# A change to a kernel

A Trainium2 kernel in raw Bass. Each change is traced through the code before it is run; then its result is given, and at the end why.

## The inputs

From the reference program:

~~~python
D_MODEL = 1024
BATCH = 1
SEQ = 512
DEPTH = 2
P_DIM = 256
D_FF = 2816
ML_HEADS = 4
ML_QK_DIM = 64
ML_V_DIM = 128
ML_CHUNK = 64
SW_Q_HEADS = 8
SW_KV_HEADS = 2
SW_HEAD_DIM = 64
WINDOW = 128
REL_BUCKETS = 32
REL_MAX_DIST = 128
EPS = 1e-6
ML_QK_W = ML_HEADS * ML_QK_DIM
ML_V_W = ML_HEADS * ML_V_DIM
SW_Q_W = SW_Q_HEADS * SW_HEAD_DIM
SW_KV_W = SW_KV_HEADS * SW_HEAD_DIM
SPLITS = (ML_QK_W, ML_QK_W, ML_V_W, ML_V_W, ML_HEADS, ML_HEADS, SW_Q_W, SW_KV_W, SW_KV_W, D_MODEL, D_MODEL)
D_IN = 2 * ML_QK_W + 2 * ML_V_W + 2 * ML_HEADS + SW_Q_W + 2 * SW_KV_W + 2 * D_MODEL
CHUNK = 128
D_MIX = D_MODEL
GMLP_HEADS = 4
GMLP_HEAD_DIM = 64
GMLP_W = GMLP_HEADS * GMLP_HEAD_DIM
SSD_HEADS = 6
SSD_HEAD_DIM = 64
SSD_W = SSD_HEADS * SSD_HEAD_DIM
SSD_GROUPS = 2
SSD_STATE = 64
SSD_CONV = 4
SSD_XBC = SSD_W + 2 * SSD_GROUPS * SSD_STATE
MLA_HEADS = 6
MLA_NOPE = 64
MLA_ROPE = 32
MLA_V = 64
MLA_W = MLA_HEADS * MLA_V
MLA_Q_RANK = 384
MLA_KV_RANK = 256
ROPE_BASE = 10000.0
def setup_inputs(seed=0):
    out = dict(first_inputs(seed))
    for name, value in second_inputs(seed + 1).items():
        if name != "x":
            out[name + "_2"] = value
    return out
def setup_inputs(seed=0):
    import zlib
    import numpy as np
    out = dict(_drawn_inputs(seed))
    spreads = {}
    factors = {'b_igate': 64.0,
     'q_norm': 6.9,
     'k_norm': 5.016,
     'sinks': 8.0,
     'ple_norm': 3.348,
     'norm_mix_g_2': 3.145,
     'gmlp_v_norm_g_2': 8.0,
     'gmlp_b_s_2': 8.0,
     'ssd_conv_b_2': 3.773,
     'ssd_norm_g_2': 18.49,
     'mla_q_norm_g_2': 8.0,
     'mla_kv_norm_g_2': 8.0,
     'norm_mlp_g_2': 2.956,
     'final_norm_g_2': 7.833,
     'ssd_d_2': 8.0}
    for name, (base, spread) in spreads.items():
        noise = np.random.default_rng([zlib.crc32(name.encode()), seed]).standard_normal(out[name].shape)
        drawn = base * np.exp(spread * noise) if base else spread * noise
        out[name] = __import__('jax').numpy.asarray(drawn.astype(out[name].dtype))
    for name, factor in factors.items():
        out[name] = (out[name] * factor).astype(out[name].dtype)
    return out
~~~

## The kernel

This version passes the check below. Parts that the changes do not touch are left out, as marked.

~~~python
from contextlib import ExitStack
import concourse.bass as bass
from concourse import mybir
F32 = mybir.dt.float32
F32R = mybir.dt.float32r
BF16 = mybir.dt.bfloat16
ALU = mybir.AluOpType
ACT = mybir.ActivationFunctionType
AX = mybir.AxisListType
P = 128
S = 512
D = 1024
KT = D // P
NT = S // P
EPS = 1e-6
NEG = -1e30
D_FF = 2816
FT = D_FF // P
# ... lines 19 to 34 left out
CQ_COL = 1542
# ... lines 36 to 38 left out
SPLIT_SLOTS = 4
TILE_BANKS = 4
AHEAD = SPLIT_SLOTS - 1
SLAB = 1024
B1_SLABS, B1_TILES = 192, 180
B2_SLABS, B2_TILES = 96, 88
S_FFN1, S_IN, S_GATE, S_A, S_B, S_OUT, S_FFN2, S_PLE = 0, 66, 84, 100, 104, 108, 116, 182
T_FFN1, T_IN, T_GATE, T_A, T_B, T_OUT, T_FFN2, T_PLE = 0, 52, 70, 86, 94, 102, 110, 162
S2_IN, S2_QB, S2_KVB, S2_OUT, S2_MLP = 0, 18, 21, 24, 32
# ... lines 48 to 51 left out
Q_MIX, Q_MLP, Q_CQ, Q_CKV, Q_SSD, Q_GV, Q_CB, Q_CW, R2 = 0, 8, 16, 19, 21, 24, 26, 31, 51
# ... lines 53 to 57 left out
class Block1:
    base_slab, slabs, base_tile, tiles = 0, B1_SLABS, 0, B1_TILES
    norms, base_norm = 4, 0
class Block2:
    base_slab, slabs = 2 * B1_SLABS, B2_SLABS
    base_tile, tiles = 2 * B1_TILES, B2_TILES
    norms, base_norm = 2, 8
class Last:
    norms, base_norm = 0, 12
def at(layer, per_layer, const, i=None, step=0):
    e = const if layer is None else layer * per_layer + const
    return e if i is None else e + i * step
def program(nc, a):
    ctx = ExitStack()
    with ctx:
        cursor = [16512]
        def place(name, shape, dt=F32, offset=None):
            size = 2 if dt == BF16 else 4
            for n in shape[1:]:
                size *= n
            if offset is None:
                offset = cursor[0]
                cursor[0] += (size + 31) // 32 * 32
            return nc.alloc_sbuf_tensor_at(name, shape, dt, offset=offset)
        def sem(name):
            return ctx.enter_context(nc.semaphore(name))
        par2 = place("par2", [P, R2])
        p2 = place("p2", [P, 2 * R2 + KT])
        first_gains = place("first_gains", [P, 5 * KT])
        small = place("small", [P, 64])
        g_first = small[:, 48:48 + KT]
# ... lines 89 to 96 left out
        x_sb = place("x_sb", [P, KT, S])
        xh = place("xh", [P, KT, S], F32R)
        xl = place("xl", [P, KT, S], F32R)
        raw = [place(f"raw{n}", [P, SLAB]) for n in range(RAW_SLOTS)]
        wh = [place(f"wh{n}", [P, SLAB], F32R) for n in range(SPLIT_SLOTS)]
# ... lines 102 to 107 stand in the diff
        const = place("const", [P, CONSTS])
        ones = place("ones", [P, P])
        union = cursor[0]
        gate_h = place("gate_h", [P, KT, 8], F32R)
        gate_l = place("gate_l", [P, KT, 8], F32R)
# ... lines 113 to 115 left out
        a_col = place("a_col", [P, NT, SSD_H], offset=union + 1024)
        dt_col = place("dt_col", [P, NT, SSD_H], offset=union + 1024 + 96)
        c_col = place("c_col", [P, NT, ML_H])
        assert cursor[0] <= 63 * 2048 and union + 1280 <= cursor[0]
# ... lines 120 to 125 stand in the diff
        def at_kb(name, kb, shape, dt=F32):
            return place(name, shape, dt, offset=region + int(kb * 1024))
        hh = at_kb("hh", 0, [P, FT, S], F32R)
        hl = at_kb("hl", 44, [P, FT, S], F32R)
# ... lines 130 to 153 left out
        ml_rows += [at_kb(f"ml_row{4 + n}", 58 + 2 * n, [ML_H, S]) for n in range(5)]
        qk_sq = at_kb("qk_sq", 58, [P, 5, S])
        lg = at_kb("lg", 68, [P, 2, SW_G, 2 * P])
        pt_sb = at_kb("pt_sb", 76, [P, 2, SW_G, P])
# ... lines 158 to 166 stand in the diff
        conv = at_kb("conv", 36, [P, 5, S])
        xs_tok = at_kb("xs_tok", 46, [P, NT, 384])
        v_tok = at_kb("v_tok", 81, [P, NT, MLA_H, 65])
        o_tok = at_kb("o_tok", 46, [P, NT, 384])
# ... lines 171 to 196 left out
        bank = [ctx.enter_context(nc.psum_tensor(f"bank{n}", [P, S], F32)) for n in range(4)]
        mb = ctx.enter_context(nc.psum_tensor("mb", [P, 4, S], F32))
        B4, B5, B6, B7 = (mb[:, n, :] for n in range(4))
        scratch = nc.dram_tensor("toeplitz_rows", [SW_H, P, TOEP], F32, kind="Internal").ap()
        names = """split_done slab_used hi_ready tile_ready tile_evacuated setup_first setup_const setup_rows setup_rel
            setup_read setup_t setup_copied rel_psum toep_row toep_out toep_in consts_ready
            x_final sq_ready ss_ready ss_psum inv_var rstd_ready xl_ready
            silu_done hidden_ready gate_landed gate_split gates_psum gate_pre log1p ml_rows_done emt_done
            v_turned v_copied c_turned c_copied bc_ready bc_copied w_ready sc_ready p_ready pv_done abs_done
            head_done num_sq ml_ss ml_inv ml_rs ml_bc ml_bc_read mo_done ha_rounded ha_ready
            qk_squared qk_ss qk_inv qk_rs qk_bc qk_bc_read qk_normed kk_psum kk_copied
            lg_ready lg_read mx_ready ex_ready pn_ready pt_ready pt_copied o_ready o_done
            sig_done mixed_ready p_landed p_turned pt_split sg_done kr_landed
            gelu_done gv_squared gv_ss gv_inv gv_rs gv_normed gv_turned gv_copied ws_landed ws_turned ws_copied
            gm_psum gm_done conv_done conv_silu z_silu xs_turned xs_copied
            dt_pre dt_log dt_rows_done dcol_turned dcol_copied cb_ready cb_copied abc_ready abc_copied sw_ready
            sp_ready y_psum y_done y_squared y_ss y_inv y_rs y_bc y_bc_read y_scaled y_rounded ssd_done
            c_squared c_ss c_inv c_rs c_bc c_scaled c_split rope_landed small_landed acc_made rk_psum rot_done
            key_rows al_ready am_ready ae_ready at_ready at_copied ao_ready ao_scaled ot_ready ao_done
            fin_y fin_turned fin_copied stored""".split()
        sm = {n: sem(n) for n in names}
        x_landed = [sem(f"x_landed{t}") for t in range(NT)]
        q_landed = [sem(f"q_landed{n}") for n in range(RAW_SLOTS)]
        raw_landed = [sem(f"raw_landed{n}") for n in range(RAW_SLOTS)]
        s = type("Sems", (), sm)
        def tiles_out(B, L, t, i=None, step=0):
            return at(L, B.tiles, B.base_tile + t + 1 + TILE_BANKS, i, step)
        def tiles_in(B, L, t, i=None, step=0):
            return at(L, B.tiles, B.base_tile + t + 1, i, step)
        def norm_no(B, L, k):
            return at(L, B.norms, B.base_norm + k + 1)
# ... lines 228 to 231 left out
        def _(sp):
            def load(B, L, n, view, src, i=None, step=0):
                need = sp.lower_val(at(L, B.slabs, B.base_slab + n + 1, i, step))
                sp.dma_start(view(raw[n % RAW_SLOTS]), src).wait_op(s.split_done, need, "sem-ge")\
                  .then_inc(raw_landed[n % RAW_SLOTS], 16)
            def as3(kt, c):
                return lambda r: r[:, 0:kt * c].rearrange("p (k c) -> p k c", k=kt)
            def cols(w, L, c0, width, i=None, step=0):
                c = c0 if i is None else i * step + c0
                sl = slice(c0, c0 + width) if i is None else bass.ds(c, width)
                return w[bass.ds(L, 1), :, sl].rearrange("l (k p) c -> p (l k) c", p=P)
            def rows2c(w, L, r0, c0, i=None, step=0):
                sl = slice(r0, r0 + 2 * P) if i is None else bass.ds(i * step + r0, 2 * P)
                return w[bass.ds(L, 1), sl, c0:c0 + S].rearrange("l (k p) c -> p (l k) c", p=P)
# ... lines 246 to 252 stand in the diff
                            load(Block1, L, n + 2 * f + part, as3(KT, P),
                                 cols(wi, L, part * D_FF + f * P, P, i, 2 * P), i, 4)
                for half in range(2):
                    n0 = n + 2 * FT + half * (FT // 2)
# ... lines 257 to 262 stand in the diff
                ffn(L, a["ffn1_wi"], a["ffn1_wo"], S_FFN1)
                sp.wait_ge(s.toep_out, 16)
                need = sp.lower_val(tiles_out(Block1, L, T_FFN1 + 43))
                sp.dma_start(bias[:], bass.AP(scratch.tensor, P - 1, [[TOEP - 1, P], [P * TOEP, SW_H], [1, 2 * P]]))\
                  .wait_op(s.tile_evacuated, need, "sem-ge").then_inc(s.toep_in, 16)
                with nc.allow_non_contiguous_dma("eight columns and parameters of a few bytes"):
                    need = sp.lower_val(L + 1)
                    sp.dma_start(gate_raw[:], cols(a["w_in"], L, GATE_COL, 8)).wait_op(s.gate_split, need, "sem-ge")\
# ... lines 271 to 274 left out
                sp.dma_start(sinks_now[:], a["sinks"][bass.ds(L, 1), :].to_broadcast([P, SW_H])).then_inc(s.small_landed, 16)
# ... lines 276 to 280 left out
                with sp.Fori(0, 4) as i:
                    for u in range(4):
                        load(Block1, L, S_GATE + u, as3(KT, P), cols(a["w_in"], L, GA_COL + u * P, P, i, 4 * P), i, 4)
                for n, w in ((S_A, "w_a"), (S_B, "w_b")):
                    for u in range(4):
                        load(Block1, L, n + u, as3(4, 2 * P), cols(a[w], L, u * 2 * P, 2 * P))
# ... lines 287 to 302 stand in the diff
                w_in = a["w_in_2"]
                def part(kt, c, c0, c1):
                    return lambda r: r[:, 0:kt * c].rearrange("p (k c) -> p k c", k=kt)[:, :, c0:c1]
                for u, tile in enumerate(ORDER2):
                    if u == 4:
                        need = sp.lower_val(at(L, B.tiles, B.base_tile + TILE_BANKS))
                        sp.dma_start(ws_raw[:], a["gmlp_w_s_2"][bass.ds(L, 1)].rearrange("l h t s -> t (l h) s"))\
                          .wait_op(s.tile_evacuated, need, "sem-ge").then_inc(s.ws_landed, 16)
# ... lines 311 to 320 left out
                    if u == U_DT:
                        with nc.allow_non_contiguous_dma("six columns"):
                            load(B, L, S2_IN + u, part(KT, P, 0, SSD_H), cols(w_in, L, DT_COL, SSD_H))
                            for c, w0, width in ((64, KR_COL, 32), (96, KR_COL + 16, 16), (112, KR_COL, 16)):
                                sp.dma_start(part(KT, P, c, c + width)(raw[(S2_IN + u) % RAW_SLOTS]),
                                             cols(w_in, L, w0, width)).then_inc(s.kr_landed, 16)
                    else:
                        c0 = tile * P if tile < 12 else CQ_COL + (tile - 13) * P
# ... lines 329 to 361 left out
            for t in range(NT):
                sp.wait_ge(s.fin_copied, 2 * t + 2)
                sp.dma_start(a["out"][0, t * P:(t + 1) * P, :], out_tok[:, t, :]).then_inc(s.stored, 16)
            sp.wait_ge(s.stored, 16 * NT)
        @block.gpsimd
        def _(gp):
# ... lines 368 to 371 left out
            gp.sem_inc(s.slab_used, AHEAD)
            gp.sem_inc(s.tile_evacuated, TILE_BANKS)
# ... lines 374 to 384 left out
        def _(pe):
            def take_slab(B, L, n, i=None, step=0):
                pe.wait_ge(s.split_done, at(L, B.slabs, B.base_slab + n + 1 + RAW_SLOTS, i, step))
                return wh[n % SPLIT_SLOTS], wl[n % SPLIT_SLOTS]
            def open_tile(B, L, t, i=None, step=0):
                pe.wait_ge(s.tile_evacuated, at(L, B.tiles, B.base_tile + t + 1, i, step))
                return bank[(B.base_tile + t) % TILE_BANKS]
            def three(out, ah, al, bh, bl, first, last, new=False):
                one = pe.matmul(out, ah, bh, start=first, stop=False)
                if new:
                    one.then_inc(s.slab_used, 1)
                pe.matmul(out, ah, bl, start=False, stop=False)
                return pe.matmul(out, al, bh, start=False, stop=last)
            def unit(B, L, n, t, rh, rl, i=None, step=0, tstep=None, wait_k=None, width=P, kts=KT, c0=0, pitch=P,
                     new=True, inc=1, part_ready=s.xl_ready):
# ... lines 400 to 423 left out
            def first_units(B, L, n, t, k):
                ready = xl_wait(B, L, k)
                for half in range(2):
                    if half:
                        sum_squares(B, L, k)
                    for u in range(4):
                        if not half:
                            take_slab(B, L, n + u)
                            open_tile(B, L, t + u)
                        out = bank[(B.base_tile + t + u) % TILE_BANKS][:]
                        h, l = wh[(n + u) % SPLIT_SLOTS], wl[(n + u) % SPLIT_SLOTS]
                        for kt in range(4 * half, 4 * half + 4):
                            if u == 0:
                                pe.wait_ge(s.xl_ready, ready(kt))
                            c = kt * P
                            last = three(out, h[:, c:c + P], l[:, c:c + P], xh[:, kt, :], xl[:, kt, :], kt == 0,
                                         kt == KT - 1, new=kt == 4 * half and (u > 0) == (half > 0))
                        if half:
                            last.then_inc(s.tile_ready, 1)
            def turn(out, in_, k=P):
                if k == P:
                    return pe.transpose(out, in_, ident)
                return pe.matmul(out, in_, const[0:k, C_IDENT:C_IDENT + k], start=True, stop=True)
            x_banks = [b[:] for b in bank] + [B4, B5, B6, B7]
            pe.wait_ge(s.setup_first, 2 * 16)
            turn(B7[:, 0:KT], rows1[R_FFN1:R_FFN1 + KT, 0, :], KT).then_inc(s.setup_t, 1)
# ... lines 450 to 461 left out
            turn(B4[:, 2 * R1 + 2 * R2:2 * R1 + 2 * R2 + KT], rows3[:], KT).then_inc(s.setup_t, 1)
# ... lines 463 to 467 left out
            def ffn(L, k, n, t, wh_count):
# ... lines 469 to 472 left out
                for half in range(2):
                    n0, t0 = n + 2 * FT + half * (FT // 2), t + 2 * FT + 4 * half
                    def down(q, i=None):
                        take_slab(Block1, L, n0 + q, i, 4)
                        h, l = wh[(n0 + q) % SPLIT_SLOTS], wl[(n0 + q) % SPLIT_SLOTS]
                        if half == 0:
                            pe.wait_ge(s.hidden_ready, at(L, 2 * FT, wh_count + 2 * q + 2, i, 8))
                        for kk_ in range(2):
                            kt = 2 * q + kk_ if i is None else i * 8 + (2 * q + kk_)
                            first, end = i is None and q == 0 and kk_ == 0, q == FT // 2 - 1 and kk_ == 1
                            for d in range(4):
# ... lines 484 to 487 left out
                                last = three(out, h[:, c:c + P], l[:, c:c + P], hh[:, kt, :], hl[:, kt, :], first, end,
                                             new=kk_ == 0 and d == 0)
                                if end:
                                    last.then_inc(s.tile_ready, 1)
                    down(0)
                    with pe.Fori(0, 2) as i:
                        for q in range(1, 5):
# ... lines 495 to 500 stand in the diff
                pe.wait_ge(s.inv_var, norm_no(Block1, L, 1))
                for g, out in ((0, B4), (1, B5)):
                    for k in range(KT):
                        last = three(out[0:ML_H, :], gate_h[:, k, 4 * g:4 * g + 4], gate_l[:, k, 4 * g:4 * g + 4],
                                     xh[:, k, :], xl[:, k, :], k == 0, k == KT - 1)
                last.then_inc(s.gates_psum, 1)
                pe.wait_ge(s.tile_evacuated, tiles_out(Block1, L, T_IN + 11))
# ... lines 508 to 589 left out
            def swa(L):
# ... lines 591 to 624 left out
                def logits(b):
                    n, g = b // SW_KV, b % SW_KV
                    if b:
                        pe.wait_ge(s.lg_read, at(L, 8, b))
# ... lines 629 to 666 left out
            def gated(L):
# ... lines 668 to 670 left out
                    if u == 0:
                        pe.wait_ge(s.o_done, at(L, 8, 8))
                    branch(L, S_B + u, T_B + 2 * u, hbh, hbl)
                for j in range(KT):
# ... lines 675 to 696 stand in the diff
                with pe.Fori(1, 3) as i:
                    for u in range(4):
                        unit(Block1, L, S_IN + u, T_IN + u, xh, xl, i, 4)
                mlstm(L)
# ... lines 701 to 706 left out
            def query_unit(L, h):
                unit(Block2, L, S2_QB + h // 2, T2_QB + h, cqh, cql, kts=3, c0=(h % 2) * P, pitch=2 * P,
                     new=h % 2 == 0)
            def gmlp(L):
# ... lines 711 to 713 left out
                pe.wait_ge(s.inv_var, norm_no(Block2, L, 0))
# ... lines 715 to 926 left out
            with pe.Fori(0, 2) as L:
# ... lines 928 to 934 left out
                for half in range(2):
# ... lines 936 to 941 left out
                    for dh in range(2):
                        n1, t1 = n0 + HALF2 + 8 * dh, t0 + HALF2 + 4 * dh
                        def down(q, i=None):
# ... lines 945 to 949 left out
                            for kk_ in range(2):
                                kt = 2 * q + kk_ if i is None else i * 8 + (2 * q + kk_)
                                first, end = i is None and q == 0 and kk_ == 0, q == 7 and kk_ == 1
                                for d in range(4):
# ... lines 954 to 957 left out
                                    last = three(out, h[:, c:c + P], l[:, c:c + P], hh[:, kt, :], hl[:, kt, :],
                                                 first, end, new=kk_ == 0 and d == 0)
# ... lines 960 to 973 left out
        def _(act):
            def round_hi(B, L, n, i=None, step=0):
                act.wait_ge(raw_landed[n % RAW_SLOTS],
                            at(L, 8 * B.slabs, 8 * (B.base_slab + n - n % 2) + 16, i, 8 * step))
                act.wait_ge(s.slab_used, at(L, B.slabs, B.base_slab + n + 1, i, step))
                if B is Block2 and n == S2_IN + U_DT:
                    act.wait_ge(s.kr_landed, at(L, 3 * 16, 3 * 16))
                if B is Block2 and i is None and S2_QB <= n < S2_OUT:
                    beside = [5 if m < S2_KVB else 1 for m in range(S2_QB, S2_OUT)]
                    k = n - S2_QB
                    act.wait_ge(q_landed[n % RAW_SLOTS], at(L, 16 * sum(beside[k % 2::2]), 16 * sum(beside[k % 2:k + 1:2])))
                act.activation(wh[n % SPLIT_SLOTS][:], raw[n % RAW_SLOTS][:], ACT.Copy).then_inc(s.hi_ready, 1)
            def ahead(B, L, n, count, i=None, step=0):
                for k in range(count):
                    if n + k + AHEAD < B.slabs:
                        round_hi(B, L, n + k + AHEAD, i, step)
            def square_half(B, L, k, half):
                act.wait_ge(s.x_final, half_no(B, L, k, half))
                if half:
                    act.wait_ge(s.ss_ready, half_no(B, L, k, 0))
                act.activation(tmp_all[:], x_sb[:, 4 * half:4 * half + 4, :], ACT.Square).then_inc(s.sq_ready, 1)
            def norm(B, L, k, n):
                if k == 0 and n is not None:
                    ahead(B, L, n, 1)
                square_half(B, L, k, 1)
                if k and n is not None:
                    ahead(B, L, n, 1)
                act.wait_ge(s.inv_var, norm_no(B, L, k))
                act.activation(rstd[:], var[:], ACT.Sqrt).then_inc(s.rstd_ready, 1)
                if n is not None:
                    ahead(B, L, n + 1, 3)
            def ffn(L, k, n, t, silu0):
                norm(Block1, L, k, n)
                def pair(f, i=None):
                    act.wait_ge(s.tile_evacuated, tiles_out(Block1, L, t + 2 * f, i, 4))
                    act.activation(tmp[f % 2][:], tmp[f % 2][:], ACT.Silu).then_inc(s.silu_done, 1)
                pair(0)
                pair(1)
                with act.Fori(1, FT // 2) as i:
                    for f in range(2):
                        round_hi(Block1, L, n + 2 * f + AHEAD, i, 4)
                        pair(f, i)
                        round_hi(Block1, L, n + 2 * f + 1 + AHEAD, i, 4)
                n0 = n + 2 * FT
                with act.Fori(0, 3) as i:
                    ahead(Block1, L, n0, 4, i, 4)
                square_half(Block1, L, k + 1, 0)
                with act.Fori(3, 5) as i:
                    ahead(Block1, L, n0, 4, i, 4)
                ahead(Block1, L, n0 + 20, 2)
            def mlstm(L):
                act.wait_ge(s.tile_evacuated, tiles_out(Block1, L, T_IN + 11))
# ... lines 1026 to 1035 left out
                act.activation(var[0:ML_H, :], ml_rows[7][:], ACT.Exp, scale=-1.0).then_inc(s.emt_done, 1)
# ... lines 1037 to 1061 left out
            def swa(L):
                act.wait_ge(s.tile_evacuated, tiles_out(Block1, L, T_IN + 17))
# ... lines 1064 to 1066 left out
                act.activation(acc[:], acc[:], ACT.Sqrt).then_inc(s.ml_rs, 1)
                act.wait_ge(s.qk_inv, at(L, 1, 1))
                act.activation(var[:], var[:], ACT.Sqrt)
                act.activation(tmp[3][0:32, :], tmp[3][0:32, :], ACT.Sqrt).then_inc(s.qk_rs, 1)
                act.wait_ge(s.ml_bc_read, at(L, ML_H, ML_H))
                act.activation(hah[:], num_sb[:], ACT.Copy).then_inc(s.ha_rounded, 1)
# ... lines 1073 to 1083 left out
            def gates(L, branch):
                act.wait_ge(s.tile_evacuated, tiles_out(Block1, L, T_GATE + 8 * branch + 7))
                for j in range(KT):
                    g = gate[8 * branch + j]
                    act.activation(g[:], g[:], ACT.Sigmoid).then_inc(s.sig_done, 1)
            def gated(L):
                ahead(Block1, L, S_A + 2, 2)
                gates(L, 1)
                ahead(Block1, L, S_B, 4)
                ahead(Block1, L, S_OUT, 5)
# ... lines 1094 to 1106 stand in the diff
            act.dma_start(onehot[:], a["onehot"]).then_inc(s.setup_rel, 16)
            for dst, r0, n, name in ((rows1, R_MIX, 8, "mix_norm"),
                                     (rows1, R_FFN2, 8, "ffn2_norm"), (rows1, R_PLE, 8, "ple_norm"),
                                     (rows2, Q_MIX, 8, "norm_mix_g_2"), (rows2, Q_MLP, 8, "norm_mlp_g_2"),
# ... lines 1111 to 1125 left out
            def copy_x(j):
                act.activation(x_sb[:, j, :], x_banks[j], ACT.Copy).then_inc(s.setup_copied, 1)
# ... lines 1128 to 1137 left out
            round_hi(Block1, None, 2)
            act.drain().then_inc(s.x_final, 1)
            square_half(Block1, None, 0, 0)
            act.wait_ge(s.toep_row, 1)
# ... lines 1142 to 1150 stand in the diff
                mlstm(L)
                swa(L)
                gated(L)
                ffn(L, 2, S_FFN2, T_FFN2, FT)
                ple(L)
            def gmlp(L):
                for u in range(4):
                    act.wait_ge(s.tile_evacuated, tiles_out(Block2, L, T2_IN + u))
# ... lines 1159 to 1164 left out
                act.activation(tmp[1][:], tmp[0][:], ACT.Sqrt).then_inc(s.gv_rs, 1)
                ahead(Block2, L, S2_IN + 6, 4)
            def ssd(L):
# ... lines 1168 to 1192 left out
                act.wait_ge(s.tile_evacuated, tiles_out(Block2, L, T2_IN + U_Z + 2))
                act.activation(proj2[:, 4:7, :], proj2[:, 4:7, :], ACT.Silu).then_inc(s.z_silu, 1)
                for h in range(SSD_H):
                    if h < SSD_H - 1:
                        weights(h + 1)
                    if h == 3:
                        act.wait_ge(s.tile_evacuated, tiles_out(Block2, L, T2_IN + U_C + 4))
                        act.activation(c_sq[:], proj2[:, 13:18, :], ACT.Square).then_inc(s.c_squared, 1)
                    ahead(Block2, L, S2_IN + U_C + 1 + h, 1)
                    if h == 4:
                        act.wait_ge(s.c_inv, at(L, 1, 1))
                        act.activation(tmp[2][:], tmp[2][:], ACT.Sqrt).then_inc(s.c_rs, 1)
                act.wait_ge(s.c_bc, at(L, 1, 1))
                act.activation(var[:], B5, ACT.Copy).then_inc(s.c_scaled, 1)
            def mla(L):
# ... lines 1208 to 1214 left out
                act.activation(tmp[0][:], tmp[0][:], ACT.Sqrt).then_inc(s.y_rs, 1)
# ... lines 1216 to 1219 left out
                for t in range(NT):
                    n = T2_KVB + 3 + t
                    act.wait_ge(s.tile_ready, tiles_in(Block2, L, n))
                    act.activation(v_tok[:, t, :, 0:64],
                                   bank[(Block2.base_tile + n) % TILE_BANKS][:, 0:6 * 64].rearrange("p (h c) -> p h c", h=MLA_H),
                                   ACT.Copy, scale=small[:, 56 + t:57 + t]).then_inc(s.tile_evacuated, 1)
# ... lines 1226 to 1230 left out
                for c in range(NT * MLA_H):
# ... lines 1232 to 1239 left out
                        copied(c - 1)
                    if c == 1:
                        act.wait_ge(s.y_scaled, at(L, 1, 1))
                        act.activation(xh[:, 2:5, :], tmp_all[:, 1:4, :], ACT.Copy).then_inc(s.y_rounded, 1)
# ... lines 1244 to 1259 stand in the diff
                ahead(B, L, B2_SLABS - 8, 2)
                square_half(B, L, B.norms, 0)
                ahead(B, L, B2_SLABS - 6, 6)
            norm(Last, None, 0, None)
        @block.vector
        def _(dve):
            def split(hi, lo, src):
                dve.tensor_copy(hi, src)
                dve.drain()
                return dve.tensor_tensor(lo, src, hi.bitcast(F32), ALU.subtract)
# ... lines 1270 to 1273 left out
            def read_tile(B, L, t, out, scale, i=None, step=0, rows=(0, P), inc=1):
                dve.wait_ge(s.tile_ready, tiles_in(B, L, t, i, step))
                r0, r1 = rows
                return dve.tensor_tensor(out, bank[(B.base_tile + t) % TILE_BANKS][r0:r1, :], scale[r0:r1, :], ALU.mult)\
                          .then_inc(s.tile_evacuated, inc)
            def x_times_gain(j, g):
                x = x_sb[:, j, :]
                dve.tensor_scalar(xh[:, j, :], x, g[:, j:j + 1], None, ALU.mult)
                dve.drain()
                dve.scalar_tensor_tensor(out=xl[:, j, :], in0=x, scalar=g[:, j:j + 1],
                                         in1=xh[:, j, :].bitcast(F32), op0=ALU.mult, op1=ALU.subtract)\
                   .then_inc(s.xl_ready, 1)
            def sum_half(B, L, k, half):
                dve.wait_ge(s.sq_ready, half_no(B, L, k, half))
                last = dve.tensor_reduce((acc, var)[half][:], tmp_all[:].rearrange("p j t -> p t j"), AX.X, ALU.add)
                if half:
                    dve.drain()
                    last = dve.tensor_tensor(acc[:], acc[:], var[:], ALU.add)
                last.then_inc(s.ss_ready, 1)
            def first_half(B, L, k, g):
                dve.drain().then_inc(s.x_final, 1)
                if g is not None:
                    for j in range(4):
                        x_times_gain(j, g)
                sum_half(B, L, k, 0)
            def norm(B, L, k, g):
                dve.drain().then_inc(s.x_final, 1)
                if g is not None:
                    for j in range(4, 6):
                        x_times_gain(j, g)
                sum_half(B, L, k, 1)
                if g is not None:
                    for j in range(6, KT):
                        x_times_gain(j, g)
                dve.wait_ge(s.ss_psum, norm_no(B, L, k))
                invert(var[:], B4, 1.0 / D).then_inc(s.inv_var, 1)
            def scaled_tile(B, L, k, t, out, i=None, step=0, rows=(0, P), inc=1):
                dve.wait_ge(s.rstd_ready, norm_no(B, L, k))
                return read_tile(B, L, t, out, rstd, i, step, rows, inc)
            def add_x(B, L, t, j, scale=1.0, inc=1):
                dve.wait_ge(s.tile_ready, tiles_in(B, L, t))
                dve.scalar_tensor_tensor(out=x_sb[:, j, :], in0=bank[(B.base_tile + t) % TILE_BANKS][:], scalar=scale,
                                         in1=x_sb[:, j, :], op0=ALU.mult, op1=ALU.add).then_inc(s.tile_evacuated, inc)
            dve.wait_ge(s.setup_t, 1)
            dve.tensor_copy(g_first, B7[:, 0:KT]).then_inc(s.setup_read, 1)
# ... lines 1319 to 1331 left out
            def ffn(L, k, g, g_next, t, silu0):
                norm(Block1, L, k, g)
                def pair(f, i=None):
                    gs, us = tmp[f % 2], tmp[2 + f % 2]
                    scaled_tile(Block1, L, k, t + 2 * f, gs[:], i, 4)
                    scaled_tile(Block1, L, k, t + 2 * f + 1, us[:], i, 4)
                    dve.drain()
                    dve.wait_ge(s.silu_done, at(L, 2 * FT, silu0 + f + 1, i, 2))
                    dve.tensor_tensor(us[:], us[:], gs[:], ALU.mult)
                    dve.drain()
                    j = f if i is None else i * 2 + f
                    split(hh[:, j, :], hl[:, j, :], us[:]).then_inc(s.hidden_ready, 1)
# ... lines 1344 to 1349 stand in the diff
                        first_half(Block1, L, k + 1, g_next)
            def mlstm(L):
                fp, ig, e1, e2, fc, cc, mm, mt, lf = ml_rows
# ... lines 1353 to 1358 left out
                for t in range(NT):
                    dve.wait_ge(s.v_turned, at(L, 5, t + 1))
                    dve.tensor_copy(mv_tok[:, t, :], mb[:, 2 + t % 2, :]).then_inc(s.v_copied, 1)
# ... lines 1362 to 1419 left out
            def gate_tile(L, g):
                scaled_tile(Block1, L, 1, T_GATE + g, gate[g][:])
            def a_tile(L, j):
                dve.wait_ge(s.sig_done, at(L, 16, j + 1))
                read_tile(Block1, L, T_A + j, gate[j][:], gate[j])
            def swa(L):
# ... lines 1426 to 1452 left out
                def biased(b):
# ... lines 1454 to 1461 left out
                    last.then_inc(s.lg_read, 1)
# ... lines 1463 to 1501 left out
            def gated(L):
                for j in range(4, KT):
                    a_tile(L, j)
                for j in range(KT):
                    ga, gb = gate[j], gate[KT + j]
                    dve.wait_ge(s.sig_done, at(L, 16, KT + j + 1))
# ... lines 1508 to 1511 left out
                    split(mh[:, j, :], ml[:, j, :], ga[:]).then_inc(s.mixed_ready, 1)
                for j in range(KT):
                    add_x(Block1, L, T_OUT + j, j)
                    if j == 3:
# ... lines 1516 to 1537 stand in the diff
                ffn(L, 0, g_first, par1[:, R_MIX:R_MIX + KT], T_FFN1, 0)
                norm(Block1, L, 1, par1[:, R_MIX:R_MIX + KT])
                dve.wait_ge(s.small_landed, at(L, 3 * 16, 3 * 16))
                dve.wait_ge(s.gate_landed, at(L, 16, 16))
                split(gate_h[:], gate_l[:], gate_raw[:]).then_inc(s.gate_split, 1)
# ... lines 1543 to 1678 left out
            def mla(L):
# ... lines 1680 to 1705 left out
                for i in range(3):
                    t = T2_KVB + i
                    src = bank[(B.base_tile + t) % TILE_BANKS]
                    dve.wait_ge(s.tile_ready, tiles_in(B, L, t))
                    dve.tensor_tensor(k96[0:64, 2 * i, :], src[0:64, :], var[0:64, :], ALU.mult)
                    dve.tensor_tensor(k96[0:64, 2 * i + 1, :], src[64:P, :], var[64:P, :], ALU.mult)\
                       .then_inc(s.tile_evacuated, 1)
# ... lines 1713 to 1742 left out
                def pair_split(i):
                    dve.wait_ge(s.ot_ready, at(L, 3, i + 1))
                    split(xh[:, 5 + i, :], xl[:, 5 + i, :], mb[:, 3, :]).then_inc(s.ao_done, 1)
# ... lines 1746 to 1765 left out
            with dve.Fori(0, 2) as L:
                B = Block2
                dve.tensor_copy(par2[:], p2[:, bass.ds(L * R2, R2)])
                dve.drain()
                norm(B, L, 0, g_first)
                gmlp(L)
                ssd(L)
# ... lines 1773 to 1779 stand in the diff
                    with dve.Fori(0, HALF2 // 4) as i:
                        for f in range(4):
                            ta, tb = tmp[f % 2], tmp[2 + f % 2]
                            scaled_tile(B, L, 1, t0 + f, ta[:], i, 4)
# ... lines 1784 to 1787 left out
                            split(hh[:, j, :], hl[:, j, :], tb[:]).then_inc(s.hidden_ready, 1)
# ... lines 1789 to 1794 left out
            dve.wait_ge(s.rstd_ready, 13)
# ... lines 1796 to 1799 left out
            for c in range(2 * NT):
                t, side = c // 2, c % 2
                dve.wait_ge(s.fin_turned, c + 1)
                dve.tensor_copy(out_tok[:, t, side * S:(side + 1) * S], mb[:, c % 4, :]).then_inc(s.fin_copied, 1)
# ... lines 1804 to 1810 left out
    for half in range(2):
# ... lines 1812 to 1854 left out
~~~

## The check

Each version is built for the chip and then run in the instruction-level simulator with its race detector on. The run must end, and the outputs must be finite and agree with the reference within bounds. A version can fail by a data race, a semaphore race, a deadlock, NaN or inf, wrong values, a read of memory that it has not written, or a refusal by the build. The simulator fills memory that was never written with NaN and refuses most reads of bytes that still belong to an earlier tile.

## Change 1, to the kernel above

~~~diff
--- before.py
+++ after.py
@@ -102,6 +102,7 @@
         wl = [place(f"wl{n}", [P, SLAB], F32R) for n in range(SPLIT_SLOTS)]
         tmp_all = place("tmp_all", [P, 4, S])
         tmp = [tmp_all[:, n, :] for n in range(4)]
+        p_tok = tmp_all[:, 0:2, :].rearrange("p a (b c) -> p (a b) c", b=2)
         rstd = place("rstd", [P, S])
         acc = place("acc", [P, S])
         var = place("var", [P, S])
@@ -120,6 +121,8 @@
         cursor[0] = 63 * 2048
         bias_at = cursor[0]
         bias = place("bias", [P, SW_H, 2 * P])
+        pth = place("pth", [P, 2, S], F32R, offset=bias_at)
+        ptl = place("ptl", [P, 2, S], F32R, offset=bias_at + 4096)
         rope = place("rope", [P, S], offset=bias_at)
         region = cursor[0]
         assert region % 2048 == 0
@@ -158,9 +161,7 @@
         mh = at_kb("mh", 24, [P, KT, S], F32R)
         ml = at_kb("ml", 0, [P, KT, S], F32R)
         gate_sg = at_kb("gate_sg", 0, [P, KT, S])
-        p_tok = at_kb("p_tok", 16, [P, NT, 2 * P])
-        pth = at_kb("pth", 20, [P, 2, S], F32R)
-        ptl = at_kb("ptl", 24, [P, 2, S], F32R)
+        ple_sb = at_kb("ple_sb", 16, [P, KT, S])
         proj2 = at_kb("proj2", 0, [P, 18, S])
         q96 = at_kb("q96", 0, [MLA_D, MLA_H, S])
         k96 = at_kb("k96", 12, [MLA_D, MLA_H, S])
@@ -246,7 +247,7 @@
             sp.dma_start(ident, a["const_pack"][:, C_IDENT:C_IDENT + P]).then_inc(s.setup_first, 16)
             for t in range(NT):
                 sp.dma_start(x_tok[:, t, :], a["x"][0, t * P:(t + 1) * P, :]).then_inc(x_landed[t], 16)
-            def ffn(L, wi, wo, n):
+            def ffn(L, wi, wo, n, with_p=False):
                 with sp.Fori(0, FT // 2) as i:
                     for f in range(2):
                         for part in range(2):
@@ -257,6 +258,10 @@
                     with sp.Fori(0, 2) as i:
                         for q in range(4):
                             load(Block1, L, n0 + q, as3(2, S), rows2c(wo, L, q * 2 * P, half * S, i, 8 * P), i, 4)
+                    if with_p and half == 0:
+                        need = sp.lower_val(at(L, 2 * FT, 2 * FT))
+                        sp.dma_start(p_tok, a["p"][bass.ds(L, 1), 0].rearrange("l (t p) c -> p (l t) c", p=P))\
+                          .wait_op(s.hidden_ready, need, "sem-ge").then_inc(s.p_landed, 16)
                     for q in range(8, FT // 2):
                         load(Block1, L, n0 + q, as3(2, S), rows2c(wo, L, q * 2 * P, half * S))
             with sp.Fori(0, 2) as L:
@@ -287,16 +292,12 @@
                 with sp.Fori(0, 2) as i:
                     for j in range(4):
                         load(Block1, L, S_OUT + j, as3(KT, P), cols(a["w_out"], L, j * P, P, i, 4 * P), i, 4)
-                ffn(L, a["ffn2_wi"], a["ffn2_wo"], S_FFN2)
+                ffn(L, a["ffn2_wi"], a["ffn2_wo"], S_FFN2, with_p=True)
+                for d in range(2):
+                    load(Block1, L, S_PLE + d, as3(2, S), cols(a["w_ple"], L, d * S, S))
                 for j in range(KT):
-                    if j == 5:
-                        need = sp.lower_val(tiles_out(Block1, L, T_FFN2 + 51))
-                        sp.dma_start(p_tok[:], a["p"][bass.ds(L, 1), 0].rearrange("l (t p) c -> p (l t) c", p=P))\
-                          .wait_op(s.tile_evacuated, need, "sem-ge").then_inc(s.p_landed, 16)
-                    load(Block1, L, S_PLE + j, as3(KT, P), cols(a["w_ple_gate"], L, j * P, P))
-                for d in range(2):
-                    load(Block1, L, S_PLE + 8 + d, as3(2, S), cols(a["w_ple"], L, d * S, S))
-            sp.wait_ge(s.lg_read, 16)
+                    load(Block1, L, S_PLE + 2 + j, as3(KT, P), cols(a["w_ple_gate"], L, j * P, P))
+            sp.wait_ge(s.tile_evacuated, tiles_out(Block1, 1, T_PLE + KT - 1))
             sp.dma_start(rope[:], a["rope_pack"]).then_inc(s.rope_landed, 16)
             with sp.Fori(0, 2) as L:
                 B = Block2
@@ -495,6 +496,12 @@
                             down(q, i)
                     for q in range(9, FT // 2):
                         down(q)
+                        if k == 2 and half == 0 and q == 9:
+                            pe.wait_ge(s.p_landed, at(L, 16, 16))
+                            for c in range(2):
+                                for m in range(NT):
+                                    last = turn(mb[:, c, m * P:(m + 1) * P], p_tok[:, m, c * P:(c + 1) * P])
+                            last.then_inc(s.p_turned, 1)
             def mlstm(L):
                 pe.wait_ge(s.setup_const, 2 * 16)
                 pe.wait_ge(s.gate_split, at(L, 1, 2))
@@ -675,22 +682,12 @@
                     unit(Block1, L, S_OUT + j, T_OUT + j, mh, ml, part_ready=s.mixed_ready,
                          wait_k=(lambda k: at(L, KT, k + 1)) if j == 0 else None)
             def ple(L):
-                first_units(Block1, L, S_PLE, T_PLE, 3)
-                for j in range(4, 6):
-                    unit(Block1, L, S_PLE + j, T_PLE + j, xh, xl)
-                pe.wait_ge(s.p_landed, at(L, 16, 16))
-                pe.wait_ge(s.inv_var, norm_no(Block1, L, 3))
-                for k in range(2):
-                    for t in range(NT):
-                        last = turn(mb[:, k, t * P:(t + 1) * P], p_tok[:, t, k * P:(k + 1) * P])
-                last.then_inc(s.p_turned, 1)
-                for j in range(6, KT):
-                    unit(Block1, L, S_PLE + j, T_PLE + j, xh, xl)
                 pe.wait_ge(s.pt_split, at(L, 1, 1))
                 for j in range(KT):
-                    end = j == KT - 1
-                    unit(Block1, L, S_PLE + 8 + j // 4, T_PLE + KT + j, pth, ptl, kts=2, c0=(j % 4) * P, pitch=S,
-                         new=j % 4 == 0, inc=3 if end else 1)
+                    unit(Block1, L, S_PLE + j // 4, T_PLE + j, pth, ptl, kts=2, c0=(j % 4) * P, pitch=S, new=j % 4 == 0)
+                first_units(Block1, L, S_PLE + 2, T_PLE + KT, 3)
+                for j in range(4, KT):
+                    unit(Block1, L, S_PLE + 2 + j, T_PLE + KT + j, xh, xl, inc=3 if j == KT - 1 else 1)
             with pe.Fori(0, 2) as L:
                 ffn(L, 0, S_FFN1, T_FFN1, 0)
                 first_units(Block1, L, S_IN, T_IN, 1)
@@ -1094,13 +1091,27 @@
                 square_half(Block1, L, 2, 0)
                 ahead(Block1, L, S_OUT + 5, 3)
             def ple(L):
-                norm(Block1, L, 3, S_PLE)
+                after, La = (Block1, 1) if L == 0 else (Block2, 0)
+                square_half(Block1, L, 3, 1)
+                ahead(Block1, L, S_PLE, 1)
+                act.wait_ge(s.tile_evacuated, tiles_out(Block1, L, T_FFN2 + 51))
                 for j in range(KT):
-                    act.wait_ge(s.tile_evacuated, tiles_out(Block1, L, T_PLE + j))
+                    if j == 4:
+                        ahead(Block1, L, S_PLE + 1, 1)
+                    act.wait_ge(s.tile_ready, tiles_in(Block1, L, T_PLE + j))
+                    act.activation(ple_sb[:, j, :], bank[(T_PLE + j) % TILE_BANKS][:], ACT.Copy).then_inc(s.tile_evacuated, 1)
+                ahead(Block1, L, S_PLE + 2, 1)
+                act.wait_ge(s.inv_var, norm_no(Block1, L, 3))
+                act.activation(rstd[:], var[:], ACT.Sqrt).then_inc(s.rstd_ready, 1)
+                ahead(Block1, L, S_PLE + 3, 3)
+                for j in range(KT):
+                    if j == 4:
+                        square_half(Block1, L, Block1.norms, 0)
+                        ahead(Block1, L, S_PLE + 6, 1)
+                    if j > 4:
+                        round_hi(after, La, j - 5)
+                    act.wait_ge(s.tile_evacuated, tiles_out(Block1, L, T_PLE + KT + j))
                     act.activation(gate_sg[:, j, :], gate_sg[:, j, :], ACT.Sigmoid).then_inc(s.sg_done, 1)
-                    if j >= 4:
-                        ahead(Block1, L, S_PLE + j, 1)
-                square_half(Block1, L, Block1.norms, 0)
             act.dma_start(rows1[R_FFN1:R_FFN1 + KT, :, :], a["ffn1_norm"].rearrange("l (r c) -> r l c", c=P))\
                .then_inc(s.setup_first, 16)
             act.dma_start(rel[0:32, :], a["rel_bias"]).then_inc(s.setup_rel, 16)
@@ -1142,9 +1153,6 @@
             act.dma_start(scratch.rearrange("h (r e) c -> (h r) e c", e=SW_H), toep[:, None, :].to_broadcast([P, SW_H, TOEP]))\
                .then_inc(s.toep_out, 16)
             for L in range(2):
-                if L:
-                    for n in range(AHEAD):
-                        round_hi(Block1, L, n)
                 ffn(L, 0, S_FFN1, T_FFN1, 0)
                 norm(Block1, L, 1, S_IN)
                 ahead(Block1, L, S_IN + 4, 8)
@@ -1244,16 +1252,18 @@
                     if c in (4, 5, 6):
                         ahead(Block2, L, S2_KVB + c - 4, 1)
                 copied(NT * MLA_H - 1)
-            with act.Fori(0, 2) as L:
+            for L in range(2):
                 B = Block2
-                for n in range(AHEAD):
-                    round_hi(B, L, n)
+                if L:
+                    for n in range(AHEAD):
+                        round_hi(B, L, n)
                 norm(B, L, 0, S2_IN)
                 gmlp(L)
                 ssd(L)
                 mla(L)
-                ahead(B, L, S2_OUT, 8)
+                ahead(B, L, S2_OUT, 5)
                 square_half(B, L, 1, 0)
+                ahead(B, L, S2_OUT + 5, 3)
                 norm(B, L, 1, S2_MLP)
                 with act.Fori(1, 2 * FT2 // 4 - 2) as i:
                     ahead(B, L, S2_MLP, 4, i, 4)
@@ -1344,6 +1354,11 @@
                 with dve.Fori(0, FT // 2) as i:
                     for f in range(2):
                         pair(f, i)
+                if k == 2:
+                    dve.wait_ge(s.p_turned, at(L, 1, 1))
+                    for c in range(2):
+                        last = split(pth[:, c, :], ptl[:, c, :], mb[:, c, :])
+                    last.then_inc(s.pt_split, 1)
                 for j in range(KT):
                     add_x(Block1, L, t + 2 * FT + j, j, 0.5)
                     if j == 3:
@@ -1516,22 +1531,23 @@
                         first_half(Block1, L, 2, par1[:, R_FFN2:R_FFN2 + KT])
             def ple(L):
                 norm(Block1, L, 3, par1[:, R_PLE:R_PLE + KT])
-                for j in range(6):
-                    scaled_tile(Block1, L, 3, T_PLE + j, gate_sg[:, j, :])
-                dve.wait_ge(s.p_turned, at(L, 1, 1))
-                for k in range(2):
-                    last = split(pth[:, k, :], ptl[:, k, :], mb[:, k, :])
-                last.then_inc(s.pt_split, 1)
-                for j in range(6, KT):
-                    scaled_tile(Block1, L, 3, T_PLE + j, gate_sg[:, j, :])
-                for j in range(KT):
+                def gate_tile(j):
+                    scaled_tile(Block1, L, 3, T_PLE + KT + j, gate_sg[:, j, :], inc=3 if j == KT - 1 else 1)
+                def gated_embedding(j):
                     dve.wait_ge(s.sg_done, at(L, KT, j + 1))
-                    read_tile(Block1, L, T_PLE + KT + j, gate_sg[:, j, :], gate_sg[:, j, :], inc=3 if j == KT - 1 else 1)
+                    dve.tensor_tensor(gate_sg[:, j, :], gate_sg[:, j, :], ple_sb[:, j, :], ALU.mult)
                     dve.drain()
                     dve.tensor_tensor(x_sb[:, j, :], x_sb[:, j, :], gate_sg[:, j, :], ALU.add)
-                    if j == 3:
-                        dve.tensor_copy(g_first, first_gains[:, bass.ds(L * KT + KT, KT)])
-                        first_half(Block1, L, Block1.norms, g_first)
+                gate_tile(0)
+                for j in range(4):
+                    if j < 3:
+                        gate_tile(j + 1)
+                    gated_embedding(j)
+                dve.tensor_copy(g_first, first_gains[:, bass.ds(L * KT + KT, KT)])
+                first_half(Block1, L, Block1.norms, g_first)
+                for j in range(4, KT):
+                    gate_tile(j)
+                    gated_embedding(j)
             with dve.Fori(0, 2) as L:
                 dve.tensor_copy(par1[:], p1[:, bass.ds(L * R1, R1)])
                 dve.drain()
@@ -1773,7 +1789,8 @@
                 mla(L)
                 for j in range(KT):
                     add_x(B, L, T2_OUT + j, j)
-                first_half(B, L, 1, par2[:, Q_MLP:Q_MLP + KT])
+                    if j == 3:
+                        first_half(B, L, 1, par2[:, Q_MLP:Q_MLP + KT])
                 norm(B, L, 1, par2[:, Q_MLP:Q_MLP + KT])
                 for half in range(2):
                     t0 = T2_MLP + half * (HALF2 + 8)
~~~

### Trace

1. The hunks in order.
 - `p_tok` becomes a view of `tmp_all[:, 0:2, :]`.
 - `pth`/`ptl` lie over `bias` (`bias_at`, +4096).
 - `ple_sb` is new at KB 16 of the region.
 - SP: the `p_tok` load moves into FFN2 (waits `hidden_ready`), `w_ple` slabs come first (182, 183) and gate slabs after (184..191). The rope load waits on `tile_evacuated`.
 - PE: turns of `p_tok` into B4/B5 move into `ffn`, after `down(9)` of half 0. In `ple` the embedding tiles come first, then the gate tiles.
 - ACT: `ple` copies embedding tiles into `ple_sb`, squares earlier and rounds the next block's first slabs. The Block2 loop unrolls and squares after five slabs.
 - DVE: `pth`/`ptl` split in FFN2. `ple` interleaves gate tiles, sigmoid products and `first_half`. Block2's `first_half` moves to `j == 3` of the output loop.

2. Sizes. `p_tok` is 2*512 = 4*256 elements, and the merge (a b) has a uniform step of 256. `pth` and `ptl` take 4096 bytes each, and `bias` is 8*256*4 = 8192, so both fit. `ple_sb` is 16 KB at 16..32, beside `gate_sg` at 0..16. The operand kinds are legal: ACT may read PSUM and write SBUF, PE reads SBUF.

3. Does the `p_tok` DMA overwrite live `tmp`? It waits `hidden_ready >= at(L, 44, 44)`, the last pair of FFN2. That pair's `split` is the last reader of `us`, and `silu_done` was waited before it. The next writer of `tmp_all` is `square_half(3, 0)`, which waits for `x_final`. DVE gives that after `dve.wait_ge(s.p_turned, ...)`, so the PE reads are finished. Closed on both sides.

4. Can the SP queue jam behind that DMA? Slabs 160..167 are issued before it. The last hidden tile needs up-projection slabs only through 159. PE waits `p_landed` after `down(9)` of half 0, and slab 169 is loaded after the DMA, which needs only hidden tiles. No cycle.

5. B4/B5. PE writes them after `p_landed`, hence after DVE's `invert` of B4 for norm 2. DVE reads them after `p_turned`. The next visible B4 write, the sum of squares for norm 3, follows `pe.wait_ge(s.pt_split, ...)`. The remaining matmuls of that FFN half use banks 0 to 3. Ordered.

6. `pth` over `bias`. The visible bias readers, in `swa`, run on DVE before the split, and the `p_turned` wait ahead of the split covers them, by way of `p_landed` and `hidden_ready`. The layer 1 bias load waits for `tiles_out(T_FFN1+43)`, long after the embedding matmuls of layer 0. The rope load waits 180+162+7+1+4 = 354, given once ACT has emptied tile T_PLE+7, so PE has read `pth`. Closed.

7. Semaphore `tile_evacuated` now gets increments from ACT and DVE. ACT starts after tile 161 is out. DVE's first gate tile is 170, and its `tile_ready` comes in half 1 of `first_units`, whose half 0 opened tiles 170..173 and so needed 166..169 evacuated. The two runs of increments do not overlap. The final `inc=3` gives 162+16+2 = 180, which agrees with B1_TILES.

8. Slabs on ACT. FFN2 rounds through 180+1+3 = 184. In `ple` come 185 (needs 182 begun), 186 at j = 4 (183 begun), 187 (184 begun), then 188, 189, 190 and 191 = S_PLE+6+3. Then 0, 1, 2 of the next block follow, with 189, 190, 191 begun. PE half 0 takes 187, which ACT rounds before it waits for `inv_var`. No deadlock, no slab lost.

9. `ple_sb` lies in old `hh`. ACT waits for tile 161 evacuated, so PE has finished `hh`. DVE reads `ple_sb[:, j, :]` after `sg_done`, and ACT issued all eight copies before the sigmoids on its strict FIFO. Fine.

10. DVE `ple` and the operands of the gate matmuls. PE does `first_units` for tiles 170..173, then `for j in range(4, KT): unit(..., S_PLE + 2 + j, T_PLE + KT + j, xh, xl, ...)`: tiles 174..177, whose contraction over D uses all eight blocks of `xh`, `xl`. DVE does `gate_tile(0)`, then j = 0: gate 1, product 0; j = 1: gate 2, product 1; j = 2: gate 3, product 2; j = 3: product 3. Next comes `first_half(Block1, L, Block1.norms, g_first)`, where `x_times_gain(j, g)` writes `xh[:, 0..3, :]` and `xl[:, 0..3, :]`. Is PE finished with those blocks?

11. DVE's highest tile wait is then tile_ready of tile 173. Tile 174 opens once 170 is evacuated, and 177 opens only when `gate_tile(3)` has evacuated 173. Between that evacuation and `x_times_gain(0)` DVE does one product, a drain, an add and a small copy. The waits there are `sg_done` up to 4, given by ACT sigmoids that wait only for tiles 170..173. `first_half` has only a drain of DVE and an increment of `x_final`. Nothing waits for `tile_ready` of 174..177. The removed order read all eight gate tiles before `first_half`, and that protection has gone.

12. Can some other edge save it? The four units each take 24 matmuls of 512 columns, and unit 177 cannot start until tile 173 is out. ACT's squares at j = 4 read `x_sb` and order nothing about PE. So at least unit 177's reads of `xh[:, 0, :]` and DVE's writes are unordered, in layer 0 already. Some schedules would also give wrong gates.

13. The Block2 hunk has the same shape: `first_half(B, L, 1, ...)` at j == 3, while output tiles 4..7 are still being made. `xh` holds the branch outputs there (`xh[:, 2:5, :]`, `xh[:, 5 + i, :]`); the output `unit` lines are left out, so this stays a likely second fault, met later.

14. Weighing. Placement, slab counts, tile counts and bank reuse close. The early `first_half` in `ple` overwrites `xh`/`xl` under the last gate matmuls with no semaphore between them. The race detector should meet this in the first layer, before any output comparison. Forecast: a data race.

Verdict before the run: it fails with a data race (chance of passing: 4 in 100).

### Result

The version failed with a data race.

~~~text
RaceCondition: Single-core race (core 0)
WRITE(xh_60) without proper synchronization with prior op READ(xh_60) which is PE instruction #4875, but this WRITE is only synchronized with PE instructions through #4824.
Prior Instruction I-5820 :  PE Matmult out=[dt.float32@bank0_set:[[512, 128], [1, 512]]] in=[dt.float32r@xh_60_set:[[4096, 128], [1, 512]], dt.float32r@wl2_70_set:[[1024, 128], [1, 128]]] start_tensor_calc=False stop_tensor_calc=False tile_size=(128, 128) tile_position=(0, 0) 
Current Instruction I-12290 : DVE TensorScalarPtr out=[dt.float32r@xh_60_set:[[4096, 128], [1, 512]]] in=[dt.float32@x_sb_59_set:[[4096, 128], [1, 512]], dt.float32@small_52_set+48:[[64, 128], [1, 1]]] op0=AluOpType.mult reverse0=False op1=AluOpType.bypass reverse1=False apply_transpose=False is_tensor_scalar_addr=False is_scalar_tensor_tensor=False is_tensor_tensor_scan=False negate_second_output=False 
~~~

## Trying a fix

Step 12 found it: the `xh_60` write is `x_times_gain(0, g_first)`; reader #4875, on `bank0` and `wl2`, fits tile 176: 4824 + 24 + 24 + 3. The gain writes must follow gate tile 177; `x_final` stays early, since ACT rounds slab 191 behind that square.

~~~diff
--- before.py
+++ after.py
@@ -1545,8 +1545,10 @@
                     gated_embedding(j)
                 dve.tensor_copy(g_first, first_gains[:, bass.ds(L * KT + KT, KT)])
-                first_half(Block1, L, Block1.norms, g_first)
+                first_half(Block1, L, Block1.norms, None)
                 for j in range(4, KT):
                     gate_tile(j)
                     gated_embedding(j)
+                for j in range(4):
+                    x_times_gain(j, g_first)
             with dve.Fori(0, 2) as L:
                 dve.tensor_copy(par1[:], p1[:, bass.ds(L * R1, R1)])
@@ -1791,5 +1793,7 @@
                     add_x(B, L, T2_OUT + j, j)
                     if j == 3:
-                        first_half(B, L, 1, par2[:, Q_MLP:Q_MLP + KT])
+                        first_half(B, L, 1, None)
+                for j in range(4):
+                    x_times_gain(j, par2[:, Q_MLP:Q_MLP + KT])
                 norm(B, L, 1, par2[:, Q_MLP:Q_MLP + KT])
                 for half in range(2):
~~~

Tile 177's `tile_ready` now precedes the gains, while squares and sums stay early. Block2's output units likely read `xh` too, so the gains there follow tile 7. The `xl_ready` order 0..3, then 4..7, and all counts stay. ACT still gets `x_final` before it must round slab 191, so no cycle arises. The remaining risk is a fault in left-out Block2 lines, such as another user of `acc` or `tmp_all`. Chance of passing: 83 in 100.

The patched version passed the check.

The run confirms that the printed race is gone and no deadlock arose, though the patched version was not run on a chip. The patch cures the fault: gains 0 to 3 now come after the wait for tile 177. "must follow gate tile 177" is too strong: the kt 0 to 3 matmuls of its unit suffice, so an overlap with its kt 4 to 7 matmuls, which the patch also gives up, would have been safe given a semaphore for it. The Block2 hunk, which also gives up its early gains, guesses at left-out `unit` lines, and no run tested it alone.

## Why change 1 failed

The rule is write after unfinished read: a buffer may be rewritten only after a wait that covers its last reader on the other engine. Before the change, DVE read all eight gate tiles ahead of `first_half`, and that protected these lines. The architecture page of the Trainium skill calls unsynchronised access to one memory by independent engines a real hazard, so a chip could compute wrong gates (not run).

The trace in hindsight. The forecast was right, by the right cause. Steps 10 and 11 decided it. Step 12 named unit 177 as the minimum, and the unit that the message shows was already left uncovered by step 11.

One detail of step 11 does not hold. `gate_tile(3)` runs at j = 2, as step 10 lists, so between the evacuation of tile 173 and `x_times_gain(0)` DVE does two products (2 and 3), each with its drain and add, and not one. None of that work waits for tiles 174 to 177, so the conclusion stands. The values 354 and 180, slabs 184 to 191 and 24 matmuls per unit hold on a recount.

Step 13 rested on left-out output `unit` lines. The failing run stopped before it could show such a fault, and the patched version moves those gains behind all eight `add_x`, so whether the early gains there raced was not tested. The passing run supports steps 2 to 9, whose lines the patched version leaves as they were.

To carry over. When a change moves an operand's refill earlier to overlap with the tail of a matmul loop, list every matmul that still reads the old operand and find a wait on the writer's engine that covers the last of them; evacuating an earlier tile covers only the matmuls up to that tile.
